# A change to a kernel

A Trainium2 kernel in raw Bass. Each change is traced through the code before it is run; then its result is given, and at the end why.

## The inputs

From the reference program:

~~~python
D_MODEL = 1024
BATCH = 1
SEQ = 1024
DEPTH = 1
CTX_LEN = 256
GRID_W = 64
D_MIX = D_MODEL
D_GMLP = D_MIX // 2
G_A = 4
GA_DIM = D_GMLP // G_A
CHUNK_A = 2 * GRID_W
D_MLSTM = D_MIX - D_GMLP
H_B = 4
HV = D_MLSTM // H_B
HK = HV // 2
D_QK = H_B * HK
CONV_W = 3
CHUNK_B = 128
N_GATES = 4 * H_B
D_IN = 2 * D_GMLP + 2 * D_QK + 2 * D_MLSTM + N_GATES
D_FF = 4 * D_MODEL
ALPHA = (2 * DEPTH) ** 0.25
BETA = (8 * DEPTH) ** -0.25
LN_EPS = 1e-5
_first_inputs = first_inputs
_narrow_inputs = first_inputs
DEPTH_2 = 2
HEAD_DIM = 64
ROT_DIM = HEAD_DIM // 4
ROPE_THETA = 500000.0
BLOCK = 128
NORM_EPS = 1e-6
RWKV_HEADS = 6
RWKV_WIDTH = RWKV_HEADS * HEAD_DIM
DECAY_RANK = 64
ICL_RANK = 64
GN_EPS = 64e-5
DECAY_SCALE = math.exp(-0.5)
DSA_HEADS = 4
DSA_WIDTH = DSA_HEADS * HEAD_DIM
IDX_HEADS = 8
IDX_DIM = 32
IDX_ROT_DIM = IDX_DIM // 4
DSA_TOPK = 256
DIL_WINDOWS = (128, 512, 2048)
DIL_RATES = (1, 4, 16)
DIL_GROUPS = 3
DIL_HEADS_PER_GROUP = 2
PLE_DIM = 256
def setup_inputs(seed=0):
    out = dict(first_inputs(seed))
    for name, value in second_inputs(seed + 1).items():
        if name != "x":
            out[name + "_2"] = value
    return out
def setup_inputs(seed=0):
    import zlib
    import numpy as np
    out = dict(_drawn_inputs(seed))
    spreads = {}
    factors = {'norm_g_2': 8.0,
     'rwkv_w_up_2': 200.0,
     'rwkv_a0_2': 8.0,
     'rwkv_a_up_2': 4.734,
     'rwkv_k_k_2': 200.0,
     'rwkv_k_a_2': 8.0,
     'rwkv_r_k_2': 5.496,
     'rwkv_ln_g_2': 200.0,
     'rwkv_ln_b_2': 200.0,
     'ple_norm_g_2': 200.0,
     'p_2': 57.995,
     'rwkv_w0_2': 39.774,
     'ple_w_gate_2': 64.0,
     'ple_w_proj_2': 58.278}
    for name, (base, spread) in spreads.items():
        noise = np.random.default_rng([zlib.crc32(name.encode()), seed]).standard_normal(out[name].shape)
        drawn = base * np.exp(spread * noise) if base else spread * noise
        out[name] = __import__('jax').numpy.asarray(drawn.astype(out[name].dtype))
    for name, factor in factors.items():
        out[name] = (out[name] * factor).astype(out[name].dtype)
    return out
~~~

## The kernel

This version passes the check below. Parts that the changes do not touch are left out, as marked.

~~~python
from collections import Counter
from contextlib import ExitStack
import math
import numpy as np
from itertools import chain, islice
import concourse.bass as bass
from concourse import mybir
F32 = mybir.dt.float32
U8 = mybir.dt.uint8
BF16 = mybir.dt.bfloat16
ALU = mybir.AluOpType
ACT = mybir.ActivationFunctionType
X = mybir.AxisListType.X
P = 128
D = 1024
KC = D // P
SEQ = 1024
CTX = 256
NT = SEQ // P
NTC = CTX // P
DMA = 16
COL = 512
D_IN = 2576
H_B, HK, HV = 4, 64, 128
G_A, GA = 4, 128
# ... lines 26 to 28 left out
VA = HV + 1
# ... lines 30 to 33 left out
START = 0
# ... lines 35 to 60 left out
    def sb(self, name, shape, dt=F32):
        return self.stack.enter_context(self.nc.sbuf_tensor(f"{self.name}_{name}", shape, dt))
    def ps(self, name, shape, dt=F32):
        return self.stack.enter_context(self.nc.psum_tensor(f"{self.name}_{name}", shape, dt))
    def sem(self, name):
        s = self.numbers.enter_context(self.nc.semaphore(f"{self.name}_{name}"))
        self.sems.append(s)
        return s
# ... lines 69 to 85 left out
        self.eng, self.sem, self.base, self.k, self.n = eng, sem, trip * per_trip, 0, per_trip
# ... lines 87 to 107 left out
def zin_weights(sp, A, W, c):
    w = 256 if c in (0, 2) else COL
    w_v = A["w_in"][0].rearrange("(k p) n -> p k n", p=P)
    sp.dma_start(W["wt"][c % 2][:, :, 0:w], w_v[:, :, ZIN_CHUNKS[c]:ZIN_CHUNKS[c] + w]).then_inc(W["w_in"][c % 2], DMA)
    if c == 0:
        sp.dma_start(W["wt"][0][:, :, 256:272], w_v[:, :, 2560:2576]).then_inc(W["w_in"][0], DMA)
def front(nc, A, hT, hC, W):
    NA, NCH, G = NT + NTC, 4, 4
# ... lines 116 to 286 left out
def mlstm_in(nc, A, S, hT, hC, WO):
    NJ, NA = 2 * H_B, NT + NTC
    W = SEQ + CTX + 1
# ... lines 290 to 292 left out
    CHUNKS = ZIN_CHUNKS
# ... lines 294 to 304 left out
    with Phase(nc, "zin") as ph:
# ... lines 306 to 340 left out
        with ph.block() as block:
            @block.sync
            def _(sp):
                def keep(j):
# ... lines 345 to 351 left out
                    for to, hs, cs in ((n, slice(0, 2), slice(0, 4)), (back(n), slice(2, 4), slice(4, 8))):
# ... lines 353 to 367 left out
                sp.dma_start(S["z2"][0:1, :].rearrange("o (a b) -> (o a) b", a=8), zero[:, :]).then_inc(z2_zero, DMA)
                for r, (c, n) in enumerate(ROUNDS):
# ... lines 370 to 372 left out
                    if r - 1 in ADA_AT:
# ... lines 374 to 378 left out
                        if i + 1 == N_ADA:
                            for j in range(2):
                                sp.wait_ge(row_kept[j], START + N_ADA // 2 * DMA)
                            for q in range(2):
                                sp.dma_start(WO["out"][:, q, :, :], A["w_out"][0][:, q * COL:(q + 1) * COL].rearrange("(k p) n -> p k n", p=P)).then_inc(WO["loaded"], DMA)
                            sp.dma_start(WO["gate"][:, :], rows_to_all(S["mod"][0, 2 * D:3 * D])).then_inc(WO["loaded"], DMA)
# ... lines 385 to 398 left out
            def _(gp):
                gp.wait_ge(WO["loaded"], START + 3 * DMA)
# ... lines 401 to 405 left out
            def _(pe):
# ... lines 407 to 458 left out
                def second(j):
# ... lines 460 to 467 left out
                    for h in range(H_B):
                        b = 64 * (h % 2)
                        out = px[:, (h // 2) * P:(h // 2 + 1) * P] if b else pa[:, 2, (h // 2) * P:(h // 2 + 1) * P]
                        at = slice(off(n), off(n) + P)
# ... lines 472 to 584 left out
            def _(dve):
# ... lines 586 to 590 left out
                def conv(q):
# ... lines 592 to 594 left out
                    s(dve.tensor_scalar(y, x[:, 1:W + 1], cw[:, 1, b:b + 1], None, ALU.mult))
                    s(dve.scalar_tensor_tensor(y, x[:, 0:W], cw[:, 0, b:b + 1], y, ALU.mult, ALU.add))
                    dve.scalar_tensor_tensor(y, x[:, 2:W + 2], cw[:, 2, b:b + 1], y, ALU.mult, ALU.add).then_inc(convd, 1)
# ... lines 598 to 663 left out
                for c in (0, CTX + 1, W + 1):
# ... lines 665 to 717 left out
    at = ROW_LAT + MID_ORDER[n] * P
    sp.dma_start(M["uv"][n % 3], S["z1"][at:at + P, 0:1024].rearrange("p (a n) -> p a n", a=2)).then_inc(M["z_in"][n % 3], DMA)
def mid_load_o(sp, S, M, n):
    at = ROW_LAT + MID_ORDER[n] * P
# ... lines 722 to 1015 left out
def mid(nc, A, S, ph, W, M, F, hT, Z):
    row = lambda q: S["mod"][0, q * D:(q + 1) * D]
    NG = G_A
    ident, wsT, bs, rows, big, scale, shift, H, const_in = (M[n] for n in "ident wsT bs rows big scale shift H const_in".split())
    w_out, w_ready = W["out"], W["ready"]
# ... lines 1021 to 1033 left out
        ph.sem(n) for n in "gstep mstep dstep scale_ready mixed_ready y_ready".split())
# ... lines 1035 to 1037 left out
    group = lambda q: slice(q * P, (q + 1) * P)
    def turn_index(kind, n):
# ... lines 1040 to 1045 left out
        return order.index((kind, n))
    with ph.block() as block:
# ... lines 1048 to 1098 left out
        def _(dve):
# ... lines 1100 to 1121 left out
            def residual(n):
# ... lines 1123 to 1127 left out
                for c in range(2):
                    at = slice(c * COL, (c + 1) * COL)
# ... lines 1130 to 1161 left out
            def token_sums():
# ... lines 1163 to 1165 left out
                lo, hi, q = slice(0, KC // 2), slice(KC // 2, KC), 2 * P
# ... lines 1167 to 1240 left out
        def _(pe):
            def mix(n):
# ... lines 1243 to 1245 left out
                for q in range(NG):
# ... lines 1247 to 1284 left out
    Z["bk"] = Z["held"].enter_context(nc.psum_tensor(name, [P, 8, COL], F32))
    return Z["bk"]
def mlp(nc, A, S, F, hT, Z):
# ... lines 1288 to 1292 left out
    group = lambda q: slice(q * P, (q + 1) * P)
# ... lines 1294 to 1298 left out
    first_of = lambda kind, half, pair=0: rounds.index((kind, half, pair, 0))
# ... lines 1300 to 1303 left out
    with Phase(nc, "mlp") as ph:
# ... lines 1305 to 1317 left out
        bk = hold_banks(nc, Z, "mlp_bk")
# ... lines 1319 to 1327 left out
        LAST = slice((NT - 1) * P, NT * P)
        w2 = A["w2"][0].rearrange("(f p) n -> p f n", p=P)
        N_CONST = 6
        LO, HI = slice(0, KC // 2), slice(KC // 2, KC)
        tok = lambda half, j: slice((2 * half + j) * QT, (2 * half + j + 1) * QT)
# ... lines 1333 to 1348 left out
        with ph.block() as block:
            @block.sync
            def _(sp):
# ... lines 1352 to 1378 left out
                for i in range(2, NR // 2):
# ... lines 1380 to 1385 left out
                    if i in stores:
                        g = stores.index(i)
# ... lines 1388 to 1404 left out
            def _(dve):
# ... lines 1406 to 1454 left out
                def combine_up(n):
                    u = up_index(n)
                    b26, b74 = bk[:, 4 * (u % 2), :], bk[:, 4 * (u % 2) + 2, :]
                    t1, t2 = slice(0, QT), slice(QT, 2 * QT)
# ... lines 1459 to 1475 left out
                def combine_pass(g):
                    lo, hi = slice(0, COL), slice(COL, D)
# ... lines 1478 to 1748 left out
            def _(pe):
# ... lines 1750 to 1753 left out
                def up(n):
# ... lines 1755 to 1761 left out
                    c1, c2 = slice(0, QT), slice(QT, 2 * QT)
# ... lines 1763 to 1884 left out
def first_block(nc, A, S, hT, Z):
    with Phase(nc, "first") as fp:
        W = {"out": carve(Z["room"], 0, [2, KC, COL]), "gate": Z["room"][:, 8 * D:9 * D], "loaded": fp.sem("w_loaded"), "ready": fp.sem("w_ready"),
             "scond": carve(Z["room"], 9 * D, [KC, 32]), "sel": fp.sb("sel", [P, 2])}
        W["w_in"] = [fp.sem(f"zin_w{j}") for j in range(2)]
        F = {"big": fp.sb("big", [P, KC * COL]), "scale": fp.sb("scale", [P, KC]), "shift": fp.sb("shift", [P, KC])}
        wt1 = carve(F["big"], 0, [KC, COL])
        with nc.sbuf_tensor("hC", [P, KC, CTX], F32) as hC, nc.sbuf_tensor("zin_wt0", [P, KC, COL], F32) as wt0:
            W["wt"] = [wt0, wt1]
            front(nc, A, hT, hC, W)
            mlstm_in(nc, A, S, hT, hC, W)
        F["last"] = fp.sb("last", [P, 2 * H_B * VA])
        with Phase(nc, "mid") as ph:
            M = mid_buffers(ph, F)
            mlstm_chain(nc, A, S, M, F, hT, wt1)
            mid(nc, A, S, ph, W, M, F, hT, Z)
        mlp(nc, A, S, F, hT, Z)
def scratch(nc):
    shapes = {"mod": (2, 6 * D), "z1": (ROWS_Z1, D_IN), "num": (10, P, 8, VA), "own": (10, P, 4, VA), "qT": (10, P, 2, P),
              "sc": (10, P, 4, 8), "t1": (SEQ, D), "xa": (SEQ, D), "x": (SEQ, D)}
    return {k: nc.dram_tensor(f"s_{k}", s, F32, kind="Internal").ap() for k, s in shapes.items()}
# ... lines 1906 to 1922 left out
HD = 64
# ... lines 1924 to 1926 left out
RW = 384
RWH = RW // HD
# ... lines 1929 to 1932 left out
IN2 = DIL0 + 4 * 384
# ... lines 1934 to 1938 left out
def heads(ap, n=RWH):
# ... lines 1940 to 1942 left out
    V, at = {}, 0
# ... lines 1944 to 1955 left out
def rwkv_spare(spare):
    V, at = {}, 0
    for n, shape in (("la", [2, RW]), ("k2", [2, RW]), ("bb", [2, RW]), ("t1", [RW]), ("f", [6, RW]), ("fn", [RW]), ("x4", [4, RW]), ("wdT", [P]),
                     ("yo", [4, RW + RWH])):
# ... lines 1960 to 1962 left out
class Opening:
    NAMES = "wd_turned wdT_ready lowrank pre halved sig cums cums_out ex_ready fn_ready f_ready x4_ready r6_ready step".split()
    def __init__(self, ph, L, hT, V, low, high):
        self.sem = {n: ph.sem(n) for n in self.NAMES}
        self.L, self.V, self.low, self.high = L, V, low, high
        self.zc, self.kk = rwkv_buffers(hT)
# ... lines 1969 to 2010 left out
    def vector(self, dve):
        s, V = self.sem, self.V
        la, k2, bb, t1, f, fn, x4, yo = (self.spare[n] for n in ("la", "k2", "bb", "t1", "f", "fn", "x4", "yo"))
        rows, kk0 = V["rows"], self.kk[:, 0, :]
# ... lines 2015 to 2044 left out
        dve.tensor_reduce(yo[:, 0, RW:RW + RWH], heads(t1[:, :]), X, ALU.add).then_inc(s["r6_ready"], 1)
# ... lines 2046 to 2053 left out
def rwkv_rows(sp, S, hT, in_, m):
    zc, kk = rwkv_buffers(hT)
    sp.dma_start(zc[:, m % 4, :], S["z2"][m * P + 1:(m + 1) * P + 1, 0:RW_IN]).then_inc(in_[m % 4], DMA)
    sp.dma_start(kk[:, m % 4, :], S["kk"][m * P:(m + 1) * P, :]).then_inc(in_[m % 4], DMA)
def rwkv(nc, A, S, l, hT, Z, L, W, ph):
    NG = 3
    LV = 5
    with ph:
# ... lines 2062 to 2065 left out
        zc, kk = rwkv_buffers(hT)
# ... lines 2067 to 2069 left out
        xT = ph.sb("xT", [P, NG, 4, P])
        mT = ph.sb("mT", [P, 2, RWH, 4, HD])
        Tb = ph.sb("Tb", [P, 2, NG, 2, 2, HD])
        PS = ph.sb("PS", [P, RWH, HD])
# ... lines 2074 to 2080 stand in the diff
        rope_step, rope_gstep = ph.sem("rope_step"), ph.sem("rope_gstep")
        names = ("ext_ready turned xT_ready scores masked TT_first T_turned p_made p_out t_made t_out "
                 "dv_made dv_ready uw_made uw_ready last_made tr_ready r2_ready S_made S_ready y_read zeroed").split()
        (ext_ready, turned, xT_ready, scores, masked, TT_first, T_turned, p_made, p_out, t_made, t_out,
# ... lines 2085 to 2088 left out
        K = NG * LV
        pairs = lambda ap: ap.rearrange("p (m t) -> p m t", t=P)
        half = lambda c: (slice(64 * c, 64 * c + 64), slice(64 * (1 - c), 64 * (1 - c) + 64))
        col = lambda h: slice(h * HD, (h + 1) * HD)
        part = lambda m, q: zc[:, m % 4, q * RW:(q + 1) * RW]
        blocks = lambda ap: ap.rearrange("p (m t) -> p m t", t=HD)
        both = (slice(0, 64), slice(64, 128))
        T_of = lambda n, h, pr: Tb[pr, n % 2, h // 2, 0, h % 2, :]
        TT_of = lambda n, h, pr: Tb[pr, n % 2, h // 2, 1, h % 2, :]
        with ph.block() as block:
            @block.sync
            def _(sp):
                def load(m):
                    sp.wait_ge(last_made, START + m - 3)
                    sp.wait_ge(ext_ready, START + m - 3)
                    rwkv_rows(sp, S, hT, in_, m)
                def store(n):
# ... lines 2106 to 2111 stand in the diff
                sp.dma_start(W["proj"][:, :, :], A["ple_w_proj_2"][l].rearrange("(k p) n -> p k n", p=P)).then_inc(W["loaded"][2], DMA)
# ... lines 2113 to 2124 stand in the diff
                    b, c = m % 2, m % 3
                    if m >= 3:
                        gp.wait_ge(last_made, START + m - 2)
# ... lines 2128 to 2133 left out
                    gp.tensor_tensor(wv[:, c, :, HD:P], heads(kk[:, m % 4, :]), heads(f[:, 3, :]), ALU.mult)
                    gp.tensor_tensor(heads(dg[:, c, :]), heads(f[:, 5, :]), bc_mid(id64[:, :], RWH), ALU.mult).then_inc(ext_ready, 1)
# ... lines 2136 to 2139 left out
                gp.wait_ge(t_made, START + K * NT)
# ... lines 2141 to 2147 left out
            def _(dve):
# ... lines 2149 to 2159 left out
                def keys(m):
# ... lines 2161 to 2170 left out
                    tt(bb[:, b, :], kk[:, m % 4, :], la[:, 1, :], ALU.mult)
# ... lines 2172 to 2178 left out
                    dve.tensor_reduce(yo[:, m % 4, RW:RW + RWH], heads(t1[:, :]), X, ALU.add).then_inc(r6_ready, 1)
# ... lines 2180 to 2190 left out
                def scaled(m):
                    b = m % 2
                    dve.wait_ge(f_ready, START + m + 1)
                    dve.wait_ge(turned, START + NG * m)
                    dve.tensor_tensor(x4[:, 0, :], kk[:, m % 4, :], f[:, 1, :], ALU.mult)
# ... lines 2196 to 2202 left out
                def mask(n, h):
                    dve.wait_ge(scores, START + n * RWH + h + 1)
# ... lines 2205 to 2207 left out
                def first_pairs(n, g):
                    L = mT[:, n % 2, 2 * g:2 * g + 2, 0, :]
                    dve.wait_ge(masked, START + n * RWH + 2 * g + 2)
                    s(dve.scalar_tensor_tensor(L, L, -1.0, bc_mid(id64[:, :], 2), ALU.mult, ALU.add))
                    dve.tensor_tensor(Tb[:, n % 2, g, 1, :, :], L, bc_mid(first[:, :], 2), ALU.mult).then_inc(TT_first, 1)
                def take_P(n, k):
                    q, g = divmod(k, NG)
                    dve.wait_ge(p_made, START + n * K + k + 1)
# ... lines 2216 to 2237 left out
                for n in range(NT + 1):
# ... lines 2239 to 2250 left out
                    if n == NT:
                        dve.wait_ge(L["dil_const"], START + 2 * DMA)
                        dve.wait_ge(L["dil_in"][0][0], START + 2 * dil_n_in(0) * DMA)
                        dve.wait_ge(turned, START + NG * NT)
                        dil_rope(dve, Z, rope_step, 0, 0, rope_tmp[0]).then_inc(L["roped"][0], 1)
                    if n <= NT:
                        rest = side(n)
                        if n < NT:
                            for k in range(K):
# ... lines 2260 to 2266 left out
            def _(act):
# ... lines 2268 to 2292 left out
                def turn_in(n, q):
                    act.wait_ge(turned, START + NG * n + q + 1)
# ... lines 2295 to 2318 left out
                def take_first(n, g):
                    act.wait_ge(T_turned, START + NG * n + g + 1)
                    act.activation(Tb[:, n % 2, g, 0, :, :], blocks(bk[:, 1 + g, 0:2 * HD]), ACT.Copy).then_inc(t_out, 1)
                def take_T(n, k):
                    g = k % NG
                    act.wait_ge(t_made, START + n * K + k + 1)
                    if k < K - NG:
                        act.activation(Tb[:, n % 2, g, :, :, :].rearrange("p a h t -> p (a h t)"), bk[:, 2 + k % 2, 0:4 * HD], ACT.Copy).then_inc(t_out, 1)
                    else:
                        act.activation(Tb[:, n % 2, g, 1, :, :], blocks(bk[:, 2 + k % 2, 2 * HD:4 * HD]), ACT.Copy).then_inc(t_out, 1)
                def side(n):
# ... lines 2330 to 2334 left out
                    if behind:
                        yield from take_S(n - 1, 0)
                        yield
# ... lines 2338 to 2343 stand in the diff
                    if n < NT:
                        for q in range(NG):
                            turn_in(n, q)
# ... lines 2347 to 2354 left out
                    if n <= NT:
                        rest = side(n)
                        if n < NT:
                            for g in range(NG):
                                take_first(n, g)
                            for k in range(K):
# ... lines 2361 to 2366 stand in the diff
            def _(pe):
                def turn_low(m):
                    pe.wait_ge(in_[m % 4], START + (m // 4 + 1) * 2 * DMA)
# ... lines 2370 to 2374 left out
                def low(m):
# ... lines 2376 to 2378 left out
                    for q in range(2):
                        pr = slice(64 * q, 64 * q + 64)
# ... lines 2381 to 2386 left out
                def turns(n):
                    pe.wait_ge(x4_ready, START + n + 1)
                    pe.wait_ge(t_out, START + (K + NG) * n)
                    for q in range(NG):
# ... lines 2391 to 2393 left out
                def score(n, g):
                    banks = ((3, 0), (1, 2), (3, 0))[g]
                    if g < 2:
                        pe.wait_ge(xT_ready, START + NG * n + (1, 3)[g])
                    else:
                        pe.wait_ge(masked, START + RWH * n + 2)
# ... lines 2400 to 2405 left out
                def turn_first(n, g):
                    pe.wait_ge(TT_first, START + NG * n + g + 1)
                    pe.wait_ge(masked, START + RWH * n + 3 + g)
# ... lines 2409 to 2412 left out
                def make_P(n, k):
                    g = k % NG
                    pe.wait_ge(t_out, START + (K + NG) * n + k + 1)
                    if k == 0:
                        pe.wait_ge(masked, START + RWH * (n + 1))
# ... lines 2418 to 2421 left out
                def make_T(n, k):
                    g = k % NG
                    pe.wait_ge(p_out, START + n * K + k + 1)
                    if k >= 2:
                        pe.wait_ge(t_out, START + (K + NG) * n + NG + k - 1)
                    for h in range(2):
                        if k < K - NG:
# ... lines 2429 to 2433 left out
                def values(n):
# ... lines 2435 to 2437 left out
                    for h in range(RWH):
# ... lines 2439 to 2441 left out
                def solved(n):
                    pe.wait_ge(dv_ready, START + n + 1)
                    pe.wait_ge(t_out, START + (K + NG) * (n + 1))
# ... lines 2445 to 2448 left out
                    for h in range(RWH):
# ... lines 2450 to 2452 left out
                def outputs(n):
# ... lines 2454 to 2459 left out
                    for h in range(RWH):
# ... lines 2461 to 2464 left out
                def chunks(n, hs):
# ... lines 2466 to 2476 left out
                    if hs[-1] == RWH - 1:
                        mm.then_inc(last_made, 1)
                def carry(n, c):
# ... lines 2480 to 2485 left out
                    for h in range(RWH):
                        pe.matmul(bk[pr, 7, col(h)], r2[pr, col(h)], St[pr, col(h)], start=False, stop=h == RWH - 1, skip_group_check=True)
                        mm = pe.matmul(bk[po, 6, col(h)], tr[pr, col(h)], St[pr, col(h)], start=False, stop=h == RWH - 1, skip_group_check=True)
                    mm.then_inc(S_made, 1)
                def tail(n):
# ... lines 2491 to 2499 left out
                    yield
                    yield
# ... lines 2502 to 2507 stand in the diff
                    ahead, behind = n + 1 < NT, n >= 1
                    if ahead:
# ... lines 2510 to 2526 left out
                    if n < NT:
                        for g in range(NG):
                            turn_first(n, g)
                        make_P(n, 0)
                        for k in range(K):
# ... lines 2532 to 2537 stand in the diff
def rope(s, dve, x, x1, x2, cos, sin, ta, tb):
    s(dve.tensor_tensor(ta[0], x1, cos, ALU.mult))
# ... lines 2540 to 2584 left out
def dsa_attend(nc, A, S, l_, hT, Z, L_, B, sc, rph):
    NM = NT * DSA_H
    R = rwkv_constants(A, l_, L_["early"])
    with Phase(nc, "datt") as ph:
        room = Z["room"]
        ident, causal = L_["ident"], B["causal"]
        gt = carve(room, 0, [2, SEQ])
        pre, mask = [room[:, 2 * SEQ:3 * SEQ], B["ikT"]], B["iqT"]
        wt, kept_out = carve(room, 3 * SEQ, [KC, RW]), B["ot"][:, 0, :, :]
        n6, kk = carve(room, 9536, [NT, RWH]), B["kk"]
        cand, ones = room[:, 6 * SEQ:7 * SEQ], room[:, 7 * SEQ:8 * SEQ]
        need = ph.sb("need", [P, 1])
        att = ph.sb("att", [P, 4, SEQ])
        nm, l = ph.sb("nm", [P, NM]), ph.sb("l", [P, NM])
        pT = ph.sb("pT", [P, 4, 4, P])
        o = carve(room, 8 * SEQ, [2, DSA_H, HD])
# ... lines 2601 to 2618 left out
        with ph.block() as block:
            @block.sync
            def _(sp):
# ... lines 2622 to 2624 left out
                sp.dma_start(tiles(S["kk"], slice(0, RW)), kk[:, :, :]).then_inc(L_["kk_stored"], DMA)
                sp.wait_ge(kept_taken, START + len(KEPT))
                _, c, w = WIN_CHUNKS[-1]
                z2 = S["z2"][1 + KEPT[0] * P:SEQ + 1, :]
                sp.dma_start(tiles(z2, slice(c, c + w)), kept_out[:, KEPT[0]:NT, :]).then_inc(L_["last_stored"], DMA)
# ... lines 2630 to 2635 left out
                for i, t in enumerate(TILE_ORDER):
                    sp.wait_ge(row_done, START + i + 1)
                    sp.dma_start(S["y2"][t * P:(t + 1) * P, :], o[:, i % 2, :, :].rearrange("p h c -> p (h c)")).then_inc(stored[i % 2], DMA)
            @block.tensor
            def _(pe):
# ... lines 2641 to 2653 left out
                def scores(p):
# ... lines 2655 to 2660 left out
                    for c in range(0, L, COL):
                        w = min(COL, L - c)
                        for h in range(2):
                            pr = slice(64 * h, 64 * h + 64)
# ... lines 2665 to 2675 left out
                def values(u):
# ... lines 2677 to 2681 left out
                    for b in range(nb):
                        for h in range(2):
                            mm = pe.matmul(po[64 * h:64 * h + 64, i % 2, p % 2 * P:(p % 2 + 1) * P], B["v"][:, b0 + b, :], pT[:, (2 * u + h) % 4, b, :],
# ... lines 2685 to 2743 left out
            def _(dve):
# ... lines 2745 to 2790 left out
                def keys_out(c):
                    by_head = lambda v: v[:, 2 * c:2 * c + 2, :].rearrange("p n (h c) -> p n h c", h=RWH)
                    dve.tensor_tensor(by_head(kk), by_head(kk), n6[:, 2 * c:2 * c + 2, :].unsqueeze(3).to_broadcast([P, 2, RWH, HD]), ALU.mult).then_inc(kk_ready, 1)
# ... lines 2794 to 2815 left out
            def _(act):
# ... lines 2817 to 2821 left out
                def take(k):
                    nb = units[k // 2][2]
                    act.wait_ge(turned, START + k + 1)
                    act.activation(pT[:, k % 4, 0:nb, :], tp[:, k % 2, 0:nb, :], ACT.Copy).then_inc(pT_ready, 1)
# ... lines 2826 to 2854 left out
def dil_views(rows, gi):
    if RATES[gi] == 1:
        return [(slice(0, P), slice(0, NT), rows.rearrange("(n p) c -> p n c", p=P))]
    if RATES[gi] == 4:
        v = rows.rearrange("(b j r) c -> b j r c", r=4, j=P)
        return [(slice(0, P), slice(b, NT, 2), v[b]) for b in range(2)]
    v = rows.rearrange("(j n m) c -> m j n c", n=NT, m=2)
    return [(slice(64 * m, 64 * m + 64), slice(0, NT), v[m]) for m in range(2)]
# ... lines 2863 to 2869 left out
def dil_rows(sp, S, Z, L, gi):
    z = dil_buffers(Z)[0]
    for q in range(3):
        c = DIL0 + 384 * q + P * gi
        for pr, ns, src in dil_views(S["z2"][1:SEQ + 1, :][:, c:c + P], gi):
# ... lines 2875 to 2889 left out
def dilated(nc, A, S, l, Z, L, W):
    NG = 3
    with Phase(nc, "dil") as ph:
# ... lines 2893 to 2896 left out
        pT = carve(L["spare"], 4096, [2, 4, P])
        o = carve(L["spare"], 5120, [NG, NT, P + 4])
# ... lines 2899 to 2907 left out
        NM = NG * NT
        has_prev = lambda m: (m // NT == 0 and m > 0) or (m // NT == 1 and m % 2 == 1)
        wide = lambda m: 2 * P if has_prev(m) else P
        n_in = lambda gi: len(dil_views(S["y2"], gi))
        y3 = S["y3"].rearrange("t b c -> t (b c)")
        with ph.block() as block:
            @block.sync
            def _(sp):
                for k, (dst, src) in enumerate(((W["out"], A["w_out_2"][l]), (W["gate"], A["ple_w_gate_2"][l]))):
                    for c in (0, COL):
                        sp.dma_start(dst[:, :, c:c + COL], src[:, c:c + COL].rearrange("(k p) n -> p k n", p=P)).then_inc(W["loaded"][k], DMA)
                for gi in range(NG):
                    sp.wait_ge(o_out, START + (gi + 1) * NT)
                    for pr, ns, dst in dil_views(y3[:, gi * (P + 4):(gi + 1) * (P + 4)], gi):
                        sp.dma_start(dst, o[pr, gi, ns, :]).then_inc(L["y3_stored"][gi], DMA)
            @block.vector
            def _(dve):
                def take_scores(m):
# ... lines 2926 to 2930 left out
                    gi, n = divmod(m, NT)
# ... lines 2932 to 2935 left out
                def take_o(m):
                    gi, n = divmod(m, NT)
# ... lines 2938 to 2950 left out
            def _(act):
                def take_qk(j):
                    gi, n = divmod(2 * j, NT)
# ... lines 2954 to 2957 left out
                def exps(m):
                    gi, n = divmod(m, NT)
# ... lines 2960 to 2965 left out
                def take_pT(m):
# ... lines 2967 to 2970 left out
                    act.activation(pT[:, m % 2, 0:2 * k, :], pt[:, m % 2, 0:2 * k, :], ACT.Copy).then_inc(pT_ready, 1)
# ... lines 2972 to 2981 left out
            def _(pe):
                def turn_qk(j):
                    gi, n = divmod(2 * j, NT)
# ... lines 2985 to 2991 left out
                def scores(m):
                    gi, n = divmod(m, NT)
# ... lines 2994 to 2997 left out
                    for h in range(2):
                        pr = slice(64 * h, 64 * h + 64)
# ... lines 3000 to 3011 left out
                def values(m):
                    gi, n = divmod(m, NT)
# ... lines 3014 to 3018 left out
                    for h in range(2):
                        for b in range(k):
                            mm = pe.matmul(po[:, h * HD:(h + 1) * HD], pT[:, m % 2, k * h + b, :], z[:, gi, n + 1 - k + b, 4 + h, :],
# ... lines 3022 to 3037 left out
def tail(nc, A, S, l, ph, W, hT, Z, L, out):
# ... lines 3039 to 3041 left out
    y1, vg, yc = carve(L["spare"], 0, [2, RW + RWH]), carve(L["spare"], 780, [2, 2, RW]), carve(L["spare"], 2316, [2, RW])
    m6, v6 = ph.sb("m6", [P, RWH]), ph.sb("v6", [P, 2, RWH])
# ... lines 3044 to 3057 left out
    bk = hold_banks(nc, Z, f"tail_bk{l}")
# ... lines 3059 to 3062 left out
    names = "mstep exped mix_ready scaled_y merged turned taken_a taken_v proj_made projected wo_made x1_half x1_ready sq1 var1 sd1 rs1 xa_ready".split()
    mstep, exped, mix_ready, scaled_y, merged, turned, taken_a, taken_v, proj_made, projected, wo_made, x1_half, x1_ready, sq1, var1, sd1, rs1, xa_ready = (
        ph.sem(n) for n in names)
# ... lines 3066 to 3069 left out
    def turn_index(kind, n):
# ... lines 3071 to 3078 left out
        return order.index((kind, n))
    with ph.block() as block:
        @block.sync
        def _(sp):
            def rows(n):
                at = slice(n * P, (n + 1) * P)
# ... lines 3085 to 3088 left out
                sp.dma_start(y1[:, n % 2, :], S["y1"][at, :]).then_inc(y_in[n % 2], DMA)
                sp.dma_start(vg[:, n % 2, :, :].rearrange("p a c -> p (a c)"), S["z2"][n * P + 1:(n + 1) * P + 1, 2 * RW:4 * RW]).then_inc(y_in[n % 2], DMA)
                sp.dma_start(yr[:, n % 2, RW:RW + 256], S["y2"][at, :]).then_inc(y_in[n % 2], DMA)
                sp.dma_start(gd[:, n % 2, :], S["z2"][n * P + 1:(n + 1) * P + 1, DIL0 + 1152:DIL0 + 1536]).then_inc(y_in[n % 2], DMA)
            def residual(n):
                at = slice(n * P, (n + 1) * P)
# ... lines 3095 to 3098 left out
            def store(n):
                at = slice(n * P, (n + 1) * P)
# ... lines 3101 to 3106 left out
            def branch(gi):
                sp.wait_ge(L["y3_stored"][gi], START + dil_n_in(gi) * DMA)
                sp.dma_start(yd[:, :, gi, :], S["y3"].rearrange("(n p) b c -> p n b c", p=P)[:, :, gi, :]).then_inc(ml_in, DMA)
# ... lines 3110 to 3114 left out
            branch(2)
            residual(0)
            rows(1)
# ... lines 3118 to 3123 stand in the diff
                    sp.wait_ge(wg_made, START + 2 * NT - 2)
                    win_weights(sp, A, Z, l + 1, 0, Z["win_w"][l + 1])
                if p >= 2:
# ... lines 3127 to 3133 left out
        def _(gp):
# ... lines 3135 to 3140 left out
            for n in range(NT):
# ... lines 3142 to 3145 left out
                s(gp.tensor_tensor(heads(V), heads(V), bc_last(y1[:, j, RW:RW + RWH], HD), ALU.mult))
# ... lines 3147 to 3154 left out
        def _(dve):
# ... lines 3156 to 3172 left out
            def center(n):
                j = n % 2
                y = heads(y1[:, j, 0:RW])
# ... lines 3176 to 3203 left out
            def first_sum(n):
                dve.wait_ge(x_in[n % 4], START + (n // 4 + 1) * DMA)
                for c in range(2):
                    at = slice(c * COL, (c + 1) * COL)
# ... lines 3208 to 3217 left out
                    dve.wait_ge(turned, START + turn_index(2, n - 1) + 1)
                dve.scalar_tensor_tensor(xa[:, :], x[:, n % 4, :], ss[:, 0, n:n + 1], g[:, 0, :], ALU.mult, ALU.mult).then_inc(xa_ready, 1)
            def second_sum(n):
# ... lines 3221 to 3227 stand in the diff
                dve.tensor_tensor(x[:, n % 4, :], x[:, n % 4, :], sg[:, :], ALU.add).then_inc(x2_ready, 1)
            def second_norm(n):
# ... lines 3230 to 3269 left out
        def _(act):
# ... lines 3271 to 3298 left out
            def take_projected(n):
                for c in range(2):
                    act.wait_ge(proj_made, START + 2 * n + c + 1)
                    act.activation(hT[:, 4 * c:4 * c + 4, n * P:(n + 1) * P], wp[:, c, :].rearrange("p (k t) -> p k t", t=P),
                                   ACT.Copy).then_inc(projected, 1)
            take_projected(0)
            take_projected(1)
# ... lines 3306 to 3308 left out
            take_projected(2)
            take_projected(3)
            for p in range(-1, NT + 3):
# ... lines 3312 to 3325 left out
                    squares(x1_ready, sq1, 0, p)
                    root(var1, sd1, 0, p)
                if 0 <= p + 2 < NT:
# ... lines 3329 to 3336 stand in the diff
        def _(pe):
            def turn(kind, n, ready, src):
                k = turn_index(kind, n)
# ... lines 3340 to 3348 left out
            def out_product(n, c):
# ... lines 3350 to 3354 left out
                for q in range(KC):
                    mm = pe.matmul(wo[:, c, :], yT[:, n % 2, q, :], W["out"][:, q, c * COL:(c + 1) * COL], start=q == 0, stop=q == KC - 1)
                mm.then_inc(wo_made, 1)
            def gate_product(n, c):
                k = turn_index(2, n)
                pe.wait_ge(W["loaded"][1], START + 2 * DMA)
# ... lines 3361 to 3364 left out
                for q in range(KC):
                    mm = pe.matmul(wg[:, c, :], xT[:, n % 2, q, :], W["gate"][:, q, c * COL:(c + 1) * COL], start=q == 0, stop=q == KC - 1)
                mm.then_inc(wg_made, 1)
# ... lines 3368 to 3374 stand in the diff
                    mm = pe.matmul(wp[:, u, 0:win_cols], hT[:, q, u * P:(u + 1) * P], win_wt[:, q, 0:win_cols], start=q == 0, stop=q == KC - 1)
                if u == WIN_AHEAD[l + 1] - 1:
                    mm.then_inc(win_made, 1)
            def proj_product(n):
                for c in range(2):
                    if n >= 1:
                        pe.wait_ge(projected, START + 2 * n - 1 + c)
                    for q in range(2):
                        mm = pe.matmul(wp[:, c, :], W["pT"][:, q, n * P:(n + 1) * P], W["proj"][:, q, c * COL:(c + 1) * COL], start=q == 0, stop=q == 1)
                    mm.then_inc(proj_made, 1)
            pe.wait_ge(W["loaded"][2], START + 2 * DMA)
            for n in range(4):
                proj_product(n)
            pe.wait_ge(W["loaded"][0], START + 2 * DMA)
            for p in range(-1, NT + 3):
# ... lines 3390 to 3402 left out
                if two and not last:
                    turn(3, p - 2, xb_ready, xb)
                if one and now:
# ... lines 3406 to 3413 stand in the diff
                pe.wait_ge(win_made, START + 1)
WIN_CHUNKS = [("idx", DSA0 + 384, 296), ("qkv", DSA0, 384), ("dg", DSA0 + 680, 256), ("", DIL0, 384), ("v", 2 * RW, RW), ("", DIL0 + 384, 384),
              ("g", 3 * RW, RW), ("gate", DIL0 + 1152, 384), ("low", 4 * RW, P), ("r", 0, RW), ("k", RW, RW), ("", DIL0 + 768, 384)]
KEPT = list(range(NT - 3, NT))
# ... lines 3418 to 3422 left out
def win2(nc, A, S, l, hT, Z, L, B, sc):
    CHUNKS = WIN_CHUNKS
# ... lines 3425 to 3428 left out
    shapes = [i for i in order if CHUNKS[i][0] in ("g", "low")]
    G, LOW, R, K = (next(i for i, c in enumerate(CHUNKS) if c[0] == n) for n in ("g", "low", "r", "k"))
# ... lines 3431 to 3434 left out
    with Phase(nc, "win2") as ph:
# ... lines 3436 to 3438 left out
        n6, k_k = carve(room, 9536, [NT, RWH]), room[:, 9584:9584 + RW]
        ikd, kd = carve(early, 0, [NT, 4, IDX_D]), carve(early, 1024, [NT, 2, HD])
        ot, kk, ident, causal = B["ot"], B["kk"], L["ident"], B["causal"]
        zp = ph.sb("zp", [P, NT, RW])
        rl = ph.sb("rl", [P, 4, 2, COL])
        bk = Z["bk"]
# ... lines 3445 to 3452 left out
        z2 = S["z2"][1:SEQ + 1, :]
        def shift(eng, i, step, q0, done):
            w = CHUNKS[i][2]
            q = order.index(i)
# ... lines 3457 to 3463 left out
        with ph.block() as block:
            @block.sync
            def _(sp):
# ... lines 3467 to 3483 left out
                for i, (kind, c, w) in enumerate(CHUNKS):
# ... lines 3485 to 3490 left out
                    if i in order:
                        q = order.index(i)
# ... lines 3493 to 3497 left out
                        sp.dma_start(zp[0:1, 0, 0:w], S["z2"][0:1, c:c + w]).then_inc(zp_in, DMA)
                        shifted(q)
                        if i in shapes:
                            sp.wait_ge(shaped, START + shapes.index(i) + 1)
                    sp.dma_start(tiles(z2, slice(c, c + w)), ot[:, j, :, 0:w]).then_inc(stored[j], DMA)
                kind, c, w = CHUNKS[-1]
                for t0, t1 in ((0, 3), (3, KEPT[0])):
                    sp.wait_ge(evicted, START + (NCH - 1) * NT + t1)
                    sp.dma_start(tiles(z2[t0 * P:t1 * P, :], slice(c, c + w)), ot[:, slot(NCH - 1), t0:t1, 0:w]).then_inc(last_stored, DMA)
# ... lines 3507 to 3509 left out
            def _(pe):
# ... lines 3511 to 3535 left out
                def score(g):
# ... lines 3537 to 3541 left out
                    for r in range(4):
                        pr = slice(32 * r, 32 * r + 32)
# ... lines 3544 to 3562 left out
            def _(act):
# ... lines 3564 to 3580 left out
                def place(n, qT, kT):
                    at = slice(n % NT * P, (n % NT + 1) * P)
# ... lines 3583 to 3594 left out
                def shape(i):
                    kind, c, w = CHUNKS[i]
                    z = ot[:, slot(i), :, 0:w] if kind == "g" else ot[:, slot(i), :, 0:64]
                    act.wait_ge(g_shifted, START + order.index(i) + 1)
                    act.activation(z, z, ACT.Silu if kind == "g" else ACT.Tanh).then_inc(shaped, 1)
                def key_squares():
                    for c in range(2):
                        at = slice(c * NT // 2, (c + 1) * NT // 2)
                        act.wait_ge(keyed, START + c + 1)
                        act.activation(zp[:, at, :], kk[:, at, :], ACT.Square).then_inc(squared, 1)
# ... lines 3605 to 3634 left out
            def _(dve):
# ... lines 3636 to 3680 left out
                by_head = lambda t: t.rearrange("p n (h c) -> p n h c", h=RWH)
                dve.wait_ge(mu_in, START + (len(order) + 1) * DMA)
                shift(dve, K, dstep, ON_POOL, d_shifted)
                dve.wait_ge(d_shifted, START + 1)
                halves = [slice(c * NT // 2, (c + 1) * NT // 2) for c in range(2)]
                for at in halves:
                    dve.tensor_tensor(kk[:, at, :], ot[:, slot(K), at, 0:RW], bc_mid(k_k[:, :], NT // 2), ALU.mult).then_inc(keyed, 1)
# ... lines 3688 to 3695 left out
def layer(nc, A, S, l, hT, Z, out):
    with Phase(nc, "layer") as lp:
# ... lines 3698 to 3704 left out
        with ExitStack() as st:
            sb = lambda n, sh: st.enter_context(nc.sbuf_tensor(f"{n}_{l}", sh, F32))
            B = {"qT": sb("d_qT", [P, 2, SEQ]), "kT": sb("d_kT", [P, SEQ]), "iqT": sb("d_iqT", [P, 2, SEQ]), "ikT": sb("d_ikT", [P, SEQ]),
                 "v": sb("d_v", [P, NT, HD]), "iw": sb("d_iw", [P, NT, IDX_H]), "g": sb("d_g", [P, NT, 256]),
                 "lo": sb("d_lo", [P, NS]), "hi": sb("d_hi", [P, NS]), "causal": sb("d_causal", [P, P]),
                 "ot": carve(spare, 0, [2, NT, RW]), "kk": carve(spare, 6144, [NT, RW])}
            sc = [sb(f"d_sc{t}", [P, (t + 1) * P]) for t in range(T0, NT)]
            win2(nc, A, S, l, hT, Z, L, B, sc)
            Z["held"].close()
# ... lines 3714 to 3720 stand in the diff
            tail(nc, A, S, l, ph, W, hT, Z, L, out)
            if out is not None:
                Z["held"].close()
# ... lines 3724 to 3726 left out
def constants_2():
# ... lines 3728 to 3748 left out
    pos = np.arange(SEQ).reshape(NT, P)
    c["rope_dsa"] = np.ascontiguousarray(np.concatenate([table(pos, 16), table(pos, 8)], -1).transpose(1, 0, 2, 3))
    orders = []
# ... lines 3752 to 3757 left out
            o = np.stack([np.concatenate([np.arange(64) * 16 + 2 * n + m for m in range(2)]) for n in range(NT)])
        orders.append(o)
# ... lines 3760 to 3766 stand in the diff
    Phase.retired, Phase.blocks = [], 0
    S = scratch(nc)
    S.update(scratch_2(nc))
    with Phase(nc, "across") as ph:
        hT = ph.sb("hT", [P, KC, SEQ])
# ... lines 3772 to 3777 left out
def kernel(**inputs):
# ... lines 3779 to 3787 left out
    out = nc.dram_tensor("out_y", (SEQ, D), F32, kind="ExternalOutput").ap()
    build_program(nc, A, out)
    r = run_bass_kernel_spmd(nc, [{f"in_{n}": a for n, a in arrays.items()}], core_ids=[0])
    return r.results[0]["out_y"].reshape(1, SEQ, D)
~~~

## The check

Each version is built for the chip and then run in the instruction-level simulator with its race detector on. The run must end, and the outputs must be finite and agree with the reference within bounds. A version can fail by a data race, a semaphore race, a deadlock, NaN or inf, wrong values, a read of memory that it has not written, or a refusal by the build. The simulator fills memory that was never written with NaN and refuses most reads of bytes that still belong to an earlier tile.

## Change 1, to the kernel above

~~~diff
--- before.py
+++ after.py
@@ -2074,7 +2074,11 @@
         wv, uw = ph.sb("wv", [P, 3, RWH, P]), ph.sb("uw", [P, RWH, P])
         r2, tr = ph.sb("r2", [P, RW]), ph.sb("tr", [P, RW])
         St = ph.sb("St", [P, RW])
+        pl = ph.sb("pl", [P, 2, D])
+        pl_made, pl_taken, pl_stored = ph.sem("pl_made"), ph.sem("pl_taken"), W["pl_stored"]
         bk = ph.ps("bk", [P, 8, 512])
+        pl_bank = bk[:, 3, 256:512]
+        quarter = lambda q: slice(q * 256, (q + 1) * 256)
         first_in, const_in, in_ = L["rw_first"], L["rw_const"], L["rw_in"]
         (wd_turned, wdT_ready, lowrank, pre, halved, sig, cums, cums_out, ex_ready, fn_ready, f_ready, x4_ready, r6_ready,
          step) = (O.sem[n] for n in O.NAMES)
@@ -2106,6 +2110,9 @@
                     sp.wait_ge(y_read, START + n + 1)
                     sp.wait_ge(r6_ready, START + n + 1)
                     sp.dma_start(S["y1"][n * P:(n + 1) * P, :], yo[:, n % 4, :]).then_inc(stored[n % 4], DMA)
+                def store_projected(i):
+                    sp.wait_ge(pl_taken, START + 4 * (i + 1))
+                    sp.dma_start(S["pl"][i * P:(i + 1) * P, :], pl[:, i % 2, :]).then_inc(pl_stored[i % 2], DMA)
                 dil_constants(sp, A, Z, L)
                 dil_rows(sp, S, Z, L, 0)
                 sp.dma_start(W["pT"][:, :, :], A["pT_2"][l].rearrange("(k p) t -> p k t", p=P)).then_inc(W["loaded"][2], DMA)
@@ -2113,12 +2120,16 @@
                 for m in range(4, NT):
                     load(m)
                     store(m - 4)
+                    if m % 2 == 0:
+                        store_projected((m - 4) // 2)
                     if m < 6:
                         for j in range(2):
                             sp.wait_ge(L["y2_stored"][j], START + NT // 2 * DMA)
                         dil_rows(sp, S, Z, L, m - 3)
                 for n in range(NT - 4, NT):
                     store(n)
+                    if n % 2 == 0:
+                        store_projected(n // 2)
             @block.gpsimd
             def _(gp):
                 def ends(m):
@@ -2338,6 +2349,12 @@
                         yield
                         yield from take_S(n - 1, 1)
                         yield from take_y(n - 1)
+                def take_projected(f):
+                    i, q = divmod(f, 4)
+                    act.wait_ge(pl_made, START + f + 1)
+                    if i >= 2:
+                        act.wait_ge(pl_stored[i % 2], START + DMA)
+                    act.activation(pl[:, i % 2, quarter(q)], pl_bank, ACT.Copy).then_inc(pl_taken, 1)
                 for n in range(NT + 1):
                     if n + 1 < NT:
                         low(n + 1)
@@ -2361,6 +2378,8 @@
                                 take_T(n, k)
                                 if k >= 3:
                                     next(rest, None)
+                                if k in (10, 13):
+                                    take_projected(2 * n + (k > 10))
                         for _ in rest:
                             pass
             @block.tensor
@@ -2502,6 +2521,15 @@
                     yield
                     carry(n, 1)
                     yield
+                def projected(f, k):
+                    i, q = divmod(f, 4)
+                    if f == 0:
+                        pe.wait_ge(W["loaded"][2], START + 2 * DMA)
+                    if k == 0:
+                        pe.wait_ge(pl_taken, START + f)
+                    mm = pe.matmul(pl_bank, W["pT"][:, k, (NT // 2 + i) * P:(NT // 2 + i + 1) * P], W["proj"][:, k, quarter(q)], start=k == 0, stop=k == 1)
+                    if k == 1:
+                        mm.then_inc(pl_made, 1)
                 pe.wait_ge(first_in, START + N_FIRST * DMA)
                 pe.wait_ge(zeroed, START + 1)
                 for n in range(NT + 1):
@@ -2532,6 +2560,12 @@
                             if k + 1 < K:
                                 make_P(n, k + 1)
                             next(rest, None)
+                            if k == 9:
+                                projected(2 * n, 0)
+                                projected(2 * n, 1)
+                            if k == 12:
+                                projected(2 * n + 1, 0)
+                                projected(2 * n + 1, 1)
                             make_T(n, k)
                     for _ in rest:
                         pass
@@ -3118,6 +3152,10 @@
             residual(1)
             sp.dma_start(g[:, 0, :], rows_to_all(A["ple_norm_g_2"][l])).then_inc(g_in, DMA)
             sp.dma_start(g[:, 1, :], rows_to_all(A["final_norm_g_2"] if last else A["norm_g_2"][l + 1])).then_inc(g_in, DMA)
+            for i in range(NT // 2):
+                sp.wait_ge(W["pl_stored"][i % 2], START + 2 * DMA)
+                at = slice((NT // 2 + i) * P, (NT // 2 + i + 1) * P)
+                sp.dma_start(hT[:, :, at], S["pl"][i * P:(i + 1) * P, :].rearrange("p (k t) -> p k t", t=P)).then_inc(W["pl_in"], DMA)
             for p in range(NT + 2):
                 if p == NT and not last:
                     sp.wait_ge(wo_made, START + 2 * NT)
@@ -3221,7 +3259,10 @@
                 for c in range(2):
                     at = sg[:, c * COL:(c + 1) * COL].rearrange("p (k t) -> p k t", t=P)
                     dve.wait_ge(sigmoid, START + 2 * n + c + 1)
-                    dve.wait_ge(projected, START + 2 * n + c + 1)
+                    if n < NT // 2:
+                        dve.wait_ge(projected, START + 2 * n + c + 1)
+                    else:
+                        dve.wait_ge(W["pl_in"], START + NT // 2 * DMA)
                     ins = dve.tensor_tensor(at, at, hT[:, 4 * c:4 * c + 4, n * P:(n + 1) * P], ALU.mult)
                 ins.then_inc(gated, 1)
                 dve.wait_ge(gated, START + n + 1)
@@ -3329,8 +3370,6 @@
                     deviations(p + 2)
                 if 0 <= p + 1 < NT and p != 0:
                     take(1, p + 1)
-                if p + 5 < NT:
-                    take_projected(p + 5)
                 if 0 <= p - 1 < NT - 1:
                     sigmoids(p - 1)
         @block.tensor
@@ -3368,7 +3407,7 @@
             def win_tile(u):
                 k = turn_index(3, u)
                 pe.wait_ge(Z["win_w"][l + 1], START + DMA)
-                pe.wait_ge(projected, START + 2 * NT)
+                pe.wait_ge(projected, START + NT)
                 pe.wait_ge(taken_a, START + k + 1)
                 pe.wait_ge(taken_v, START + k + 1)
                 for q in range(KC):
@@ -3406,8 +3445,6 @@
                     gate_product(p - 1, 0)
                 if 0 <= p + 1 < NT:
                     turn(1, p + 1, merged, yr[:, (p + 1) % 2, :])
-                if p + 5 < NT:
-                    proj_product(p + 5)
                 if one and now:
                     gate_product(p - 1, 1)
             if not last:
@@ -3714,7 +3751,8 @@
             rph = Phase(nc, "rwkv")
             dsa_attend(nc, A, S, l, hT, Z, L, B, sc, rph)
         with Phase(nc, "tail") as ph:
-            W = {"proj": ph.sb("w_proj", [P, 2, D]), "pT": ph.sb("pT", [P, 2, SEQ]), "loaded": [ph.sem(f"w_loaded{k}") for k in range(3)]}
+            W = {"proj": ph.sb("w_proj", [P, 2, D]), "pT": ph.sb("pT", [P, 2, SEQ]), "loaded": [ph.sem(f"w_loaded{k}") for k in range(3)],
+                 "pl_stored": [ph.sem(f"pl_stored{j}") for j in range(2)], "pl_in": ph.sem("pl_in")}
             rwkv(nc, A, S, l, hT, Z, L, W, rph)
             W["out"], W["gate"] = ph.sb("w_out", [P, KC, D]), ph.sb("w_gate", [P, KC, D])
             dilated(nc, A, S, l, Z, L, W)
@@ -3760,7 +3798,7 @@
     c["rope_dil"] = np.ascontiguousarray(table(np.concatenate(orders), 16).transpose(1, 0, 2, 3))
     return c
 def scratch_2(nc):
-    shapes = {"z2": (SEQ + 1, IN2), "y1": (SEQ, RW + RWH), "y2": (SEQ, 256), "kk": (SEQ, RW), "y3": (SEQ, 3, P + 4)}
+    shapes = {"z2": (SEQ + 1, IN2), "y1": (SEQ, RW + RWH), "y2": (SEQ, 256), "kk": (SEQ, RW), "y3": (SEQ, 3, P + 4), "pl": (SEQ // 2, D)}
     return {k: nc.dram_tensor(f"s_{k}", s, F32, kind="Internal").ap() for k, s in shapes.items()}
 def build_program(nc, A, out):
     Phase.used.clear()
~~~

### Trace

1. Hunks in order.
 - rwkv buffers: `pl` [P, 2, D], semaphores `pl_made`, `pl_taken` and `W["pl_stored"]`, and `pl_bank = bk[:, 3, 256:512]`.
 - rwkv sync: `store_projected`, called after `store(m - 4)` for even m and after `store(n)` for even n.
 - rwkv scalar: `take_projected(f)`, called after k = 10 and k = 13.
 - rwkv tensor: `projected(f, k)`, called at k = 9 and k = 12 before `make_T`.
 - tail sync: four DMAs from `S["pl"]` into `hT`, counted on `W["pl_in"]`.
 - tail vector: `second_sum` waits on `pl_in` for n >= 4.
 - tail scalar and tensor: `take_projected(p + 5)` and `proj_product(p + 5)` go; `win_tile` waits for NT instead of 2 * NT.
 - layer and scratch: new semaphores in the tail phase, and `"pl": (SEQ // 2, D)`.

2. Values and layout. In rwkv, NT = 8 gives f = 2n, 2n+1 = 0..15, so i = f // 4 = 0..3 and q = 0..3. The product is `pT[:, k, (4+i)*P ...]` against `proj[:, k, quarter(q)]`, which is [tokens, 256 columns], k = 0 and 1 adjacent. Four quarters make one row block of 1024. The removed tail path put the same [tokens, 512] halves into `hT[:, 4c:4c+4, tokens]` under "(k t)". The new load uses `"p (k t) -> p k t"` with t = P, so column k*128+t lands in the same place. The values agree.

3. Operands before first use. `pT` and `proj` are loaded by SP at the start of rwkv on `W["loaded"][2]`; `projected(0, 0)` waits for `START + 2 * DMA`. PE is in order, so later products are covered. The matmul writes 256 fp32 within one bank, and ACT copies it to SBUF, both legal. The space needed by `pl` is 8 KiB per partition; the total cannot be formed from the printed lines.

4. Could the stores deadlock? SP at m = 4 waits for `pl_taken` 4, reached when n = 1 ends (two per n). At m = 6 it waits for 8, reached at the end of n = 3, before tile 7 is needed ahead of n = 7. The last ones wait for 12 and 16, met at n = 5 and n = 7. ACT at i = 2 (n = 4) waits for `pl_stored[0] >= 16`, from the store issued at m = 4. At i = 3 it waits for `pl_stored[1] >= 16`, from m = 6, which needs only n = 3. No cycle shows.
 `pl_stored[0]` takes its second increment only after `pl_taken` 12, and ACT can reach that only past its wait for the first store. So two DMAs never fill one count together.

5. ACT against PE. `take_projected(2n)` at k = 10 waits for `pl_made` 2n+1, issued by PE at k = 9 before `make_T(n, 9)`. `projected(2n+1)` waits for `pl_taken` 2n+1, which ACT gives at k = 10 without needing PE past k = 10. No cycle there.

6. Tail. `projected` now ends at 2 * 4 = 8 = NT, so the `win_tile` wait is met and still covers all wp reads by ACT. `second_sum(n)` for n < 4 uses counts up to 8. `pl_in` reaches 4 * 16 = 64 = `NT // 2 * DMA`, and all four loads are awaited. Each load waits for `pl_stored[i % 2] >= 32`, both stores of that parity, so the DRAM reads are ordered. The removed product and its copy go together, and no wait on them remains.

7. Bank 3 sharing. The banks of T follow from `take_T`: it reads `bk[:, 2 + k % 2, ...]`, so odd k uses bank 3, columns 0:256 for k < 12 and 128:256 for k = 13. `pl_bank` is columns 256:512 of the same bank, all partitions. Are two engines ever in bank 3 without an order? By the PSUM page of the Trainium skill, TensorE writing and ScalarE reading one bank and quadrant at once is a collision even at disjoint columns.

8. The write at k = 9. The PE order is `make_P(n, 10)`, `projected(2n)`, `make_T(n, 9)`. `make_P(n, 10)` waits for `t_out` 18n + 11, which is 3 `take_first` and `take_T` 0..7. The bank 3 read by `take_T(n, 7)` is therefore over, and `take_T(n, 9)` awaits a later matmul. This place is ordered.

9. The read at k = 10. ACT runs `take_T(n, 10)`, a side step, then `take_projected(2n)`, reading bank 3. PE meanwhile goes from `make_T(n, 10)` to `make_P(n, 12)`, which waits for `t_out` 18n + 13 = 3 + takes 0..9, then to `make_T(n, 11)`, which writes bank 3. Its waits are `p_out` n*15 + 12 and `t_out` 18n + 3 + 10, again takes 0..9. Neither covers `take_T(n, 10)`, much less `take_projected(2n)` behind it. `pl_taken` is not awaited until k = 12. So `make_T(n, 11)` may write bank 3 while ACT reads it.

10. The write at k = 12. `make_P(n, 13)` waits for `t_out` 18n + 14, which is takes 0..10. `projected(2n + 1, 0)` then waits for `pl_taken` 2n + 1, meaning `take_projected(2n)`. On ACT the next T read is `take_T(n, 11)`, from bank 3 columns 0:256, and nothing makes PE wait for it. The end of `take_projected(2n)` lets PE write bank 3 and lets ACT move towards reading bank 3. With n = 0: `pl_taken` = 1 releases f = 1, and `t_out` need only be 14, while `take_T(0, 11)` makes it 15. An overlap is likely on the ordinary schedule, not only possible.

11. Could the side step between close it? Part of that generator is left out. The printed `turns(n + 1)` waits for `t_out` 18(n + 1), which needs `take_T(n, 14)` and so cannot have run at k = 12. No printed wait orders PE behind `take_T(n, 11)`.

12. The read after k = 13. `take_projected(2n + 1)` follows `take_T(n, 13)`, so `make_T(n, 13)` is complete. `turns(n + 1)` waits for `take_T(n, 14)`, behind it on ACT's FIFO, so turns ahead of the next scores hold bank 3 back. Ordered. The `start` flag clears bits of bank 3 only; the two matmuls of a projection are adjacent and the finished T data stays.

13. Weighing. Values, counts and stores close. The fault is bank 3: `make_T(n, 11)` against `take_projected(2n)`, and `projected(2n + 1)` against `take_T(n, 11)`, both a TensorE write and a ScalarE read of one bank on the same partitions with no wait between, from n = 0 on. The columns are disjoint, so a check by bytes alone would let it by, and an omitted side wait could narrow it. The forecast is a PSUM bank conflict.

Verdict before the run: it fails with a data race (chance of passing: 24 in 100).

### Result

The version failed with a data race.

~~~text
PsumBankConflict: PSUM bank conflict (core 0): Activation READ(rwkv_bk) and the earlier PE WRITE(rwkv_bk) both use PSUM bank 3, partitions 0-31, and nothing orders them: the earlier instruction is PE instruction #4103 and engine Activation is only synchronized with PE instructions through #4092.
Prior Instruction I-13541 :  PE Matmult out=[dt.float32@rwkv_bk_set+1728:[[4096, 64], [1, 64]]] in=[dt.float32@rwkv_Tb_set+704:[[1536, 64], [1, 64]], dt.float32@rwkv_PS_set+320:[[384, 64], [1, 64]]] start_tensor_calc=True stop_tensor_calc=True tile_size=(64, 64) tile_position=(0, 0) 
Current Instruction I-12715 : ACT Activation wait:S[rwkv_pl_made]>=1 out=[dt.float32@rwkv_pl_set:[[2048, 128], [1, 256]]] in=[dt.float32@rwkv_bk_set+1792:[[4096, 128], [1, 256]], 0, 1, 0] func=ActivationFunctionType.Copy  update:S[rwkv_pl_taken]++1
~~~

## Trying a fix

Step 9 found it: out +1728 is bank 3, column 192, `make_T(0, 11)` with g = 2, head 5 (PE #4103); `rwkv_pl_made`>=1 is `take_projected(0)`, synchronized only through #4092. Step 10's pair needs mending too. Each projection's read must finish before PE's next bank-3 write.

~~~diff
--- before.py
+++ after.py
@@ -2377,8 +2377,8 @@
                             for k in range(K):
                                 take_T(n, k)
+                                if k in (9, 11):
+                                    take_projected(2 * n + (k > 9))
                                 if k >= 3:
                                     next(rest, None)
-                                if k in (10, 13):
-                                    take_projected(2 * n + (k > 10))
                         for _ in rest:
                             pass
@@ -2564,7 +2564,9 @@
                                 projected(2 * n, 0)
                                 projected(2 * n, 1)
-                            if k == 12:
+                            if k == 11:
                                 projected(2 * n + 1, 0)
                                 projected(2 * n + 1, 1)
+                            if k == 13:
+                                pe.wait_ge(pl_taken, START + 2 * n + 2)
                             make_T(n, k)
                     for _ in rest:
~~~

Each projection is now written just before an odd `make_T` and read just after its `take_T`. PE waits for `pl_taken` before bank 3 is written at k = 11 and k = 13; `make_P` already awaits `take_T` 9 and 11. No side step separates the ACT reads, so a new cycle is unlikely. Counts and space stay. A left-out bank-3 user or a hidden fault in the tail is the remaining risk. Chance of passing: 85 in 100.

The patched version passed the check.

The run confirms that the patched version passes the check (not run on a chip). The patch cures the fault: it orders step 10's pair as well as step 9's, though the two hunks ran only together, so neither is proven alone. PE now holds `make_T(n, 11)` and `make_T(n, 13)` until a projection copy ends, which gives up that overlap; all sixteen projections remain in rwkv. The printed lines show no other place to mend.

## Why change 1 failed

The deciding rule comes from the message and the PSUM page of the Trainium skill: bank and quadrant count, not address. Before the change, ACT read bank 3 in this loop through the odd takes, and `make_T(n, k)` waits for `t_out` 18n + k + 2, which covers takes 0 to k - 2, the last of them on its own bank.

A chip could be harmed: the page measures TensorE write against ScalarE read colliding at disjoint columns, with wrong data (this kernel on a chip: not run).

The trace in hindsight. The forecast was right. Step 9 decided it, and the message's pair fits it at n = 0.

Step 10's finding, `projected(2n + 1)` against `take_T(n, 11)`, is sound on the printed waits (18n + 14, against 18n + 15 needed) but was not reported. The patched version does not have it: the second projection is written at k = 11, behind takes 0 to 9, and read after `take_T(n, 11)`.

Steps 11 and 12 lean on partly left-out generator lines. The result settles step 13's doubt about an omitted side wait for the first pair: no hidden wait ordered it. Step 11 is about the second pair, which the result leaves open.

To carry over. When a new matmul output is put in unused columns of a bank another loop already cycles through, list every later write to that bank in the quadrants they share, and check that it is ordered before or after the new read, not just after the loop's own takes. Check too that the new write is ordered against each of the loop's own reads of that bank by another engine.
